# A change to a kernel

A Trainium2 kernel in raw Bass. Each change is traced through the code before it is run; then its result is given, and at the end why.

## The inputs

From the reference program:

~~~python
D_MODEL = 1024
BATCH = 1
SEQ = 512
DEPTH = 2
HEAD_DIM = 64
BLK = 128
NEG = -1e30
RMS_EPS = 1e-6
FOX_HEADS = 8
DIL_HEADS = 8
DIL_BRANCHES = ((128, 1), (512, 4), (2048, 16))
MLA_HEADS = 8
MLA_Q_RANK = 384
MLA_KV_RANK = 256
MLA_NOPE = 64
MLA_ROPE = 32
MLA_V = 64
ROPE_THETA = 10000.0
SWA_Q_HEADS = 8
SWA_KV_HEADS = 2
SWA_WINDOW = 128
N_GROUPS = 4
EXPERTS_PER_GROUP = 8
N_EXPERTS = N_GROUPS * EXPERTS_PER_GROUP
EXPERT_TOPK = 2
D_EXPERT = 256
EVEN_SPLIT = [FOX_HEADS * HEAD_DIM] * 3 + [FOX_HEADS] + [DIL_HEADS * HEAD_DIM] * 3
EVEN_IN = sum(EVEN_SPLIT)
EVEN_MIX = (FOX_HEADS + DIL_HEADS) * HEAD_DIM
ODD_SPLIT = [MLA_Q_RANK, MLA_KV_RANK, MLA_ROPE, SWA_Q_HEADS * HEAD_DIM, SWA_KV_HEADS * HEAD_DIM, SWA_KV_HEADS * HEAD_DIM]
ODD_IN = sum(ODD_SPLIT)
ODD_MIX = MLA_HEADS * MLA_V + SWA_Q_HEADS * HEAD_DIM
N_EVEN = (DEPTH + 1) // 2
N_ODD = DEPTH // 2
kernel_name = "hybrid_fox_dilated_mla_swa_hmoe"
F32 = jnp.float32
_drawn_inputs = setup_inputs
def setup_inputs(seed: int = 0) -> dict:
    key = jax.random.key(seed)
    ks = jax.random.split(key, 24)
    def nrm(k, shape, scale):
        return scale * jax.random.normal(k, shape, F32)
    def gain(k, shape):
        return 1.0 + 0.01 * jax.random.normal(k, shape, F32)
    return {
        "x": nrm(ks[0], (BATCH, SEQ, D_MODEL), 1.0),
        "attn_norm": gain(ks[1], (DEPTH, D_MODEL)),
        "ffn_norm": gain(ks[2], (DEPTH, D_MODEL)),
        "final_norm": gain(ks[3], (D_MODEL,)),
        "e_w_in": nrm(ks[4], (N_EVEN, D_MODEL, EVEN_IN), D_MODEL ** -0.5),
        "e_b_f": jax.random.uniform(ks[5], (N_EVEN, FOX_HEADS), F32, 1.0, 4.0),
        "e_w_out": nrm(ks[6], (N_EVEN, EVEN_MIX, D_MODEL), EVEN_MIX ** -0.5),
        "o_w_in": nrm(ks[7], (N_ODD, D_MODEL, ODD_IN), D_MODEL ** -0.5),
        "o_q_norm": gain(ks[8], (N_ODD, MLA_Q_RANK)),
        "o_kv_norm": gain(ks[9], (N_ODD, MLA_KV_RANK)),
        "o_w_uq": nrm(ks[10], (N_ODD, MLA_Q_RANK, MLA_HEADS * (MLA_NOPE + MLA_ROPE)), MLA_Q_RANK ** -0.5),
        "o_w_ukv": nrm(ks[11], (N_ODD, MLA_KV_RANK, MLA_HEADS * (MLA_NOPE + MLA_V)), MLA_KV_RANK ** -0.5),
        "o_sinks": nrm(ks[12], (N_ODD, SWA_Q_HEADS), 1.0),
        "o_w_out": nrm(ks[13], (N_ODD, ODD_MIX, D_MODEL), ODD_MIX ** -0.5),
        "moe_w_group": nrm(ks[14], (DEPTH, D_MODEL, N_GROUPS), D_MODEL ** -0.5),
        "moe_b_group": nrm(ks[15], (DEPTH, N_GROUPS), 0.01),
        "moe_w_router": nrm(ks[16], (DEPTH, D_MODEL, N_EXPERTS), D_MODEL ** -0.5),
        "moe_b_router": nrm(ks[17], (DEPTH, N_EXPERTS), 0.01),
        "moe_w_gate": nrm(ks[18], (DEPTH, N_GROUPS, EXPERTS_PER_GROUP, D_MODEL, D_EXPERT), D_MODEL ** -0.5),
        "moe_w_up": nrm(ks[19], (DEPTH, N_GROUPS, EXPERTS_PER_GROUP, D_MODEL, D_EXPERT), D_MODEL ** -0.5),
        "moe_w_down": nrm(ks[20], (DEPTH, N_GROUPS, EXPERTS_PER_GROUP, D_EXPERT, D_MODEL), D_EXPERT ** -0.5),
    }
def setup_inputs(seed=0):
    import zlib
    import numpy as np
    out = dict(_drawn_inputs(seed))
    spreads = {}
    factors = {'final_norm': 36.074,
     'o_q_norm': 5.558,
     'o_kv_norm': 4.512,
     'moe_b_group': 3.225,
     'o_sinks': 8.0}
    for name, (base, spread) in spreads.items():
        noise = np.random.default_rng([zlib.crc32(name.encode()), seed]).standard_normal(out[name].shape)
        drawn = base * np.exp(spread * noise) if base else spread * noise
        out[name] = __import__('jax').numpy.asarray(drawn.astype(out[name].dtype))
    for name, factor in factors.items():
        out[name] = (out[name] * factor).astype(out[name].dtype)
    return out
~~~

## The kernel

This version passes the check below. Parts that the changes do not touch are left out, as marked.

~~~python
import concourse.bass as bass
from concourse import mybir
from contextlib import ExitStack
import numpy as np
DM, S, C = 1024, 512, 4
KD = DM // 128
H, HD = 8, 64
NE, DE, SLOTS = 32, 256, 64
QR, KVR, NOPE, ROPE = 384, 256, 64, 32
OOB = 1 << 20
BIG = 1e30
MAXOV = (2 * S - 1) // SLOTS
C_ID, C_TRI, C_ONE, C_CAUSAL, C_DIL, C_SWA = 0, 128, 256, 384, 896, 1408
C_IOTA, C_TOK, C_OOB, C_THR, C_EPS, C_RANK = 1664, 1696, 1712, 1713, 1720, 1721
C_END = 1721 + 128
# ... lines 16 to 56 left out
def trunk(nc, x, attn_norm, ffn_norm, final_norm, e_w_in, e_b_f, e_w_out, o_w_in, o_q_norm, o_kv_norm,
# ... lines 58 to 69 left out
    ewin_v = e_w_in.rearrange("a (k p) n -> p (a k) n", p=128)
# ... lines 71 to 74 left out
    FOX0, ZF0, DIL0 = 0, 3 * fw, 3 * fw + H
# ... lines 76 to 93 left out
    with ctx:
        def sb(name, shape, dt=f32):
            return ctx.enter_context(nc.sbuf_tensor(name, shape, dt))
        def sem(name):
            return ctx.enter_context(nc.semaphore(name))
        h = sb("h", [128, C, DM])
        hnT = sb("hnT", [128, KD, S])
        Q = sb("Q", [128, H, S])
# ... lines 102 to 104 left out
        W = [sb(f"W{i}", [128, 4096]) for i in range(4)]
        D = [sb(f"D{i}", [128, 2048]) for i in range(4)]
        P = sb("P", [128, 2, 1280])
        PT = sb("PT", [128, 1280])
        cst = sb("cst", [128, C_END])
        nm = sb("nm", [128, 8])
        den = sb("den", [128, 8])
        rden = sb("rden", [128, 8])
        esink = sb("esink", [128, 8])
        sinks = sb("sinks", [128, 2 * H])
        ssq = sb("ssq", [128, 8])
        rstd = sb("rstd", [128, 8])
# ... lines 117 to 126 stand in the diff
        flatK = K[:, :, :].rearrange("p h s -> p (h s)")
        flatV = V[:, :, :].rearrange("p c s -> p (c s)")
        gain = P[:, 0, 0:DM]
        eps = cst[:, C_EPS:C_EPS + 1]
# ... lines 131 to 136 left out
        wr = flatV[:, 1024:1312].rearrange("p (k n) -> p k n", k=KD)
# ... lines 138 to 160 left out
        rank_hot = P[:, 0, 0:1024].rearrange("p (n r) -> p n r", n=2 * C)
        facts = PT[:, 0:1024].rearrange("p (n q e) -> p n q e", n=2 * C, q=4)
        R = P[:, 1, :]
        def r(at, *dims):
            n = int(np.prod(dims))
            v = R[:, at:at + n]
            if len(dims) == 2:
                v = v.rearrange("p (a b) -> p a b", a=dims[0])
            if len(dims) == 3:
                v = v.rearrange("p (a b c) -> p a b c", a=dims[0], b=dims[1])
            return v
        lg, gmax, gexp, gsum = r(0, 4, 36), r(144, 4), r(148, 4, 4), r(164, 4)
        gw, gpick, gmin, goh, gpen = r(168, 4), r(172, 4, 4), r(188, 4), r(192, 4, 4), r(208, 4, 4)
# ... lines 174 to 180 stand in the diff
        rpos = [r(1156, 4), r(1160, 4)]
        rslot = [r(736, 4), r(740, 4)]
        extra, ends = R[0:1, 1164:1196], R[0:1, 1196:1228]
        oe, ostart = R[0:1, 1228:1243], R[0:1, 1243:1258]
        ovbig = [P[0:1, 0, 0:480], P[0:1, 0, 480:960]]
        s_const = sem("const_loaded")
        s_heads = sem("head_constants_loaded")
        s_x = [sem(f"x_loaded{c}") for c in range(C)]
        s_small = sem("small_loaded")
        s_ld = [sem(f"tile_loaded{i}") for i in range(4)]
        s_gain = sem("gain_loaded")
        s_sq = sem("squares_summed")
        s_sqrt = sem("root_taken")
        s_hn = sem("normed_rows")
        s_nt = sem("norm_transposed")
        s_ntA = sem("norm_t_out_act")
        s_ntV = sem("norm_t_out_dve")
# ... lines 198 to 225 left out
        s_lg = sem("router_logits")
# ... lines 227 to 230 left out
        s_facts = sem("slot_facts")
        s_slots = sem("slots_filled")
        s_idx = sem("expert_indices")
        s_ncell = sem("further_tiles_listed")
# ... lines 235 to 239 left out
        s_gu = sem("gate_up_done")
# ... lines 241 to 244 left out
        s_y = sem("down_done")
# ... lines 246 to 250 left out
        s_yld = [sem(f"expert_rows_loaded{c}") for c in range(C)]
# ... lines 252 to 257 left out
        def tile_ready(n):
            return 48 * (n // 4 + 1)
        def last_read(n):
# ... lines 261 to 264 left out
            if n < T_ODD:
                return s_y, n - T_MOE[0] + 1
            if n < T_ODD + 6:
                return s_pj, (28, 30, 34, 36, 44, 52)[n - T_ODD]
# ... lines 269 to 277 stand in the diff
            def load_cols(n, src, c0, width):
# ... lines 279 to 289 stand in the diff
                for s in range(4):
                    slot_free(T_MOE[lay] + s)
                    load_expert(lay, s, s, s_ld[s])
# ... lines 293 to 300 stand in the diff
                n_over = sp.value_load(ncells[0:1, 0:1], min_val=0, max_val=MAXOV)
                with sp.If(n_over > 0):
                    sp.wait_ge(s_y, NE * (lay + 1))
                    with sp.Fori(0, n_over) as o:
                        ex = sp.value_load(ncells[0:1, bass.ds(o + 1, 1)], min_val=0, max_val=NE - 1)
                        rk = sp.value_load(ncells[0:1, bass.ds(o + (1 + MAXOV), 1)], min_val=1, max_val=7)
                        sp.wait_ge(o_["out"], o + 2)
                        load_expert(lay, ex, 0, o_["loaded"])
                        tv = tab_dram[lay].rearrange("(r e) w -> r (e w)", e=NE)
                        for half in range(2):
                            sp.dma_start(orec[64 * half:64 * half + 64, :],
                                         tv[bass.ds(sp.snap(rk * SLOTS), SLOTS), bass.ds(sp.snap(ex * 4), 4)])\
# ... lines 313 to 326 stand in the diff
            for k in range(3):
                dst = W[(T_ODD + 4) % 4][:, 0:3072].rearrange("p (k h n) -> p k h n", k=3, h=H)
                sp.dma_start(dst[:, k, :, 0:96],
                             o_w_uq[0, 128 * k:128 * k + 128, :].rearrange("p (h n) -> p h n", h=H))\
                  .then_inc(s_ld[(T_ODD + 4) % 4], 16)
            slot_free(T_ODD + 5)
            sp.dma_start(W[(T_ODD + 5) % 4][:, 0:2048].rearrange("p (k n) -> p k n", k=2),
                         o_w_ukv.rearrange("a (k p) n -> p (a k) n", p=128)).then_inc(s_ld[(T_ODD + 5) % 4], 48)
# ... lines 335 to 338 left out
            for c in range(C):
                sp.wait_ge(s_hn, 16 + c + 1)
                sp.dma_start(out[0, 128 * c:128 * c + 128, :], hn_row[:, c, :]).then_inc(s_out, 16)
            sp.wait_ge(s_out, 16 * C)
        @block.gpsimd
        def _(pool):
# ... lines 345 to 347 left out
            def then(ins):
                order[0] += 1
                ins.then_inc(s_pl, 1)
# ... lines 351 to 364 stand in the diff
                               const_aug[2:4, 0:kv_heads * S]).then_inc(s_aug, 16)
            def routing(lay):
                pool.wait_ge(s_oga, 8 * lay + 1)
                pool.dma_start(wr[:, :, 0:4], moe_w_group[lay].rearrange("(k p) n -> p k n", p=128)).then_inc(s_small, 16)
                pool.dma_start(wr[:, :, 4:36], moe_w_router[lay].rearrange("(k p) n -> p k n", p=128)).then_inc(s_small, 16)
                pool.dma_start(rbias[:, 0:4], moe_b_group[lay:lay + 1, :].partition_broadcast(128)
                               .rearrange("a b n -> a (b n)")).then_inc(s_small, 16)
                pool.dma_start(rbias[:, 4:36], moe_b_router[lay:lay + 1, :].partition_broadcast(128)
                               .rearrange("a b n -> a (b n)")).then_inc(s_small, 16)
# ... lines 374 to 377 left out
            def gather(lay, dst, idx_col, done):
                pool.indirect_dma_start(out=dst, out_offset=None, in_=hn_dram[lay],
                                        in_offset=bass.IndirectOffsetOnAxis(ap=idx_col, axis=0),
                                        bounds_check=last_half_row, oob_is_err=False).then_inc(done, 16)
            def scatter(lay, src, idx_col, done):
                pool.indirect_dma_start(out=y_dram[lay],
                                        out_offset=bass.IndirectOffsetOnAxis(ap=idx_col, axis=0),
                                        in_=src, in_offset=None,
                                        bounds_check=last_result, oob_is_err=False).then_inc(done, 16)
            def expert_rows(lay):
                base = NE * lay
                pool.wait_ge(s_idx, lay + 1)
                pool.wait_ge(s_hnst, 64 * (lay + 1))
                for s in range(4):
# ... lines 392 to 397 stand in the diff
                with pool.Fori(0, NE - 7, 4) as e0:
                    for s in range(4):
# ... lines 400 to 408 left out
                for s in range(4):
                    e = NE - 4 + s
                    scatter_first(e, s, slice(e, e + 1))
                    pool.wait_ge(s_ib, 64 * lay + 4 + 2 * (NE - 4) + s + 1)
# ... lines 413 to 415 left out
            def further_tiles(lay):
                o_ = ov[lay]
                pool.wait_ge(s_ncell, lay + 1)
                n_over = pool.value_load(ncells[0:1, 0:1], min_val=0, max_val=MAXOV)
                with pool.If(n_over > 0):
# ... lines 421 to 425 left out
                    for kc in range(2 * C):
                        pool.indirect_dma_start(out=tab_dram[lay],
                                                out_offset=bass.IndirectOffsetOnAxis(ap=slot[:, kc:kc + 1], axis=0),
                                                in_=rec[:, 4 * kc:4 * kc + 4], in_offset=None,
                                                bounds_check=S * NE - 1, oob_is_err=False).then_inc(o_["table"], 16)
# ... lines 431 to 440 left out
                        hold(3).then_inc(o_["out"], 1)
            def load_expert_rows(lay):
# ... lines 443 to 449 stand in the diff
            alibi_rows(H)
            pool.wait_ge(s_zfv, 5)
# ... lines 452 to 455 left out
            pool.dma_start(Q[65:66, :, :].rearrange("p h s -> p (h s)"), const_aug[2:3, :]).then_inc(s_aug, 16)
            pool.dma_start(Q[64:65, :, :].rearrange("p h s -> p (h s)"), c_dram[1:2, :]).then_inc(s_aug, 16)
            pool.dma_start(K[65:66, :, :].rearrange("p h s -> p (h s)"), c_dram[0:1, :]).then_inc(s_aug, 16)
            pool.wait_ge(s_tr, 4 * 2 * H)
            load_gain(1)
# ... lines 461 to 467 stand in the diff
            pool.wait_ge(s_nt, 8 * 3)
            alibi_rows(2)
            pool.wait_ge(s_tr, 4 * 3 * H)
            pool.dma_start(qkv_gain[:, 0:QR], o_q_norm[0:1, :].partition_broadcast(128)
                           .rearrange("a b n -> a (b n)")).then_inc(s_small, 16)
            pool.dma_start(qkv_gain[:, QR:QR + KVR], o_kv_norm[0:1, :].partition_broadcast(128)
                           .rearrange("a b n -> a (b n)")).then_inc(s_small, 16)
            pool.dma_start(qrot, const_qrot).then_inc(s_small, 16)
            pool.dma_start(P[:, 0, 1152:1280], const_krot).then_inc(s_small, 16)
            t = T_ODD + 4
            pool.wait_ge(s_ld[t % 4], tile_ready(t))
            uq = W[t % 4][:, 0:3072].rearrange("p (kh n) -> p kh n", n=128)
            nc.gpsimd.tensor_copy(uq[:, :, 96:112], uq[:, :, 80:96]).then_inc(s_perm, 1)
            nc.gpsimd.tensor_copy(uq[:, :, 112:128], uq[:, :, 64:80]).then_inc(s_perm, 1)
            pool.wait_ge(s_tr, 4 * 4 * H)
            load_gain(3)
# ... lines 484 to 490 stand in the diff
            pe.wait_ge(s_const, 16)
            group = [0]
            def group_start():
# ... lines 494 to 496 left out
                    pe.wait_ge(s_pjV, g - 1)
                group[0] += 1
# ... lines 499 to 505 stand in the diff
                        if c or v:
                            pe.wait_ge((s_ntA, s_ntV)[half], 4 * v + c)
                        for kk in range(4):
                            k = 4 * half + kk
# ... lines 510 to 522 stand in the diff
                                                start=(k == 0), stop=(k == KD - 1))
                    last.then_inc(s_pj, 1)
            def project_rows(n, c0, width, per_group):
                w = w_tile(n)
                pe.wait_ge(s_ld[n % 4], tile_ready(n))
                for c in range(C):
# ... lines 529 to 531 left out
                    for k in range(KD):
                        last = nc.tensor.matmul(b[:, at:at + width], hnT[:, k, 128 * c:128 * c + 128],
                                                w[:, k, c0:c0 + width], start=(k == 0), stop=(k == KD - 1))
                    if c % per_group == per_group - 1:
                        last.then_inc(s_pj, 1)
# ... lines 537 to 546 left out
            def transposes(f, u):
                g = H * f + u
                pe.wait_ge(s_nrm, 4 * g + 4)
                for j in range(4):
                    if g:
                        pe.wait_ge((s_teA, s_teV)[j % 2], 2 * g - 1 + j // 2)
                    for a, i in enumerate(q_chunks(f, j)):
                        at = p_col(f, i) + 128 * (j - FIRST_KEY[f][i])
                        last = nc.tensor.transpose(bank[pt_bank[j]][:, 128 * a:128 * a + 128],
                                                   P[:, u % 2, at:at + 128], ident)
                    last.then_inc(s_tr, 1)
            def pair_outputs(f, u):
# ... lines 559 to 563 left out
                for j in range(4):
                    pe.wait_ge((s_teA, s_teV)[j % 2], 2 * (g + 1) + j // 2 + 1)
                    n = 128 * len(q_chunks(f, j))
                    for a in range(2):
                        vc = 64 * (u // 4) if f == SWA else 64 * (u + a)
                        last = nc.tensor.matmul(bank[5][64 * a:64 * a + 64, 128 * j:128 * j + n],
                                                V[:, j, vc:vc + 64], PTs[a][:, pt_col(f, j):pt_col(f, j) + n],
                                                start=(j == 0), stop=(j == 3), skip_group_check=True)
                last.then_inc(s_pv, 1)
# ... lines 573 to 587 left out
            def mixer_out(lay, n0):
                pe.wait_ge(s_oev, 8 * (lay + 1))
                for half in range(2):
                    n = n0 + half
                    pe.wait_ge(s_ld[n % 4], tile_ready(n))
                    for c in range(C):
                        g = 8 * lay + 4 * half + c
                        if g >= 2:
                            pe.wait_ge(s_oga, g - 1)
                        for k in range(KD):
                            last = nc.tensor.matmul(bank[g % 2][:, :], oT[:, k, 128 * c:128 * c + 128],
# ... lines 599 to 610 stand in the diff
                        nc.tensor.matmul(bank[7][:, 32 * c:32 * c + 32], ones, ohs[:, cc, :],
                                         start=(cc == 0), stop=False)
                    nc.tensor.matmul(bank[7][:, 32 * c:32 * c + 32], tri, ohs[:, c, :], start=(c == 0), stop=True)
# ... lines 614 to 621 stand in the diff
                last.then_inc(s_slots, 1)
            def transpose_rows(e2, src):
                for k in range(4):
                    last = nc.tensor.transpose(bank[e2][:, 128 * k:128 * k + 128],
                                               src.rearrange("p (x k) -> p k x", k=4)[:, k, :], ident)
                return last
            def gate_up(e2, w):
                for half in range(2):
                    for k in range(4):
# ... lines 631 to 634 left out
                        last = nc.tensor.matmul(bank[2 + e2][64:128, 0:256], xt, w[:, 2048 + at:2304 + at],
                                                start=first, stop=end)
                return last
            def hidden_transposes(e2):
                for c in range(2):
                    last = nc.tensor.transpose(bank[4][:, 128 * c:128 * c + 128],
                                               hid[e2].rearrange("p (x c) -> p c x", c=2)[:, c, :], ident)
                return last
            def down(e2, d):
                for c in range(2):
                    nc.tensor.matmul(bank[5 + e2][0:64, :], hT[e2][:, 64 * c:64 * c + 64],
                                     d[:, 1024 * c:1024 * c + 512], start=(c == 0), stop=(c == 1))
                    last = nc.tensor.matmul(bank[5 + e2][64:128, :], hT[e2][:, 64 * c:64 * c + 64],
                                            d[:, 1024 * c + 512:1024 * c + 1024], start=(c == 0), stop=(c == 1))
                return last
            def experts(lay):
# ... lines 651 to 653 left out
                def step(e, s, more, wait_out=True):
                    e2 = s % 2
                    pe.wait_ge(s_ld[s], e * 12 + (tile_ready(t0 + s) - 12 * s))
                    pe.wait_ge(s_xte, e + (base + 1))
                    gate_up(e2, W[s]).then_inc(s_gu, 1)
# ... lines 659 to 668 left out
                    down(e2, D[s]).then_inc(s_y, 1)
# ... lines 670 to 676 left out
            def further_tiles(lay):
                o_ = ov[lay]
                pe.wait_ge(s_ncell, lay + 1)
                n_over = pe.value_load(ncells[0:1, 0:1], min_val=0, max_val=MAXOV)
                with pe.If(n_over > 0):
                    with pe.Fori(0, n_over) as o:
# ... lines 683 to 686 left out
                        gate_up(0, W[0]).then_inc(o_["gu"], 1)
                        pe.wait_ge(o_["hid"], o + 1)
                        hidden_transposes(0).then_inc(o_["ht"], 1)
                        pe.wait_ge(o_["hte"], o + 1)
# ... lines 691 to 702 stand in the diff
            for n in range(3, 5):
                project_features(n, 4)
            first_scores(FOX, 20, 80)
            project_rows(5, 0, 512, 1)
# ... lines 707 to 713 stand in the diff
            norm_transposes(2)
            norm_ready(2)
            project_features(T_ODD, 4)
            project_features(T_ODD + 1, 1)
# ... lines 718 to 722 left out
            for c in range(C):
# ... lines 724 to 727 left out
                for k in range(4):
                    last = nc.tensor.transpose(bank[3][:, 128 * k:128 * k + 128], cq_row[:, c, 128 * k:128 * k + 128], ident)
                last.then_inc(s_lt, 1)
# ... lines 731 to 736 left out
            for hh in range(H):
                b = group_start()
                for k in range(3):
                    last = nc.tensor.matmul(b[:, :], uq[:, k, hh, :], hnT[:, k, :], start=(k == 0), stop=(k == 2))
                last.then_inc(s_pj, 1)
            t = T_ODD + 5
            pe.wait_ge(s_ld[t % 4], tile_ready(t))
            ukv = W[t % 4][:, 0:2048].rearrange("p (k h n) -> p k h n", k=2, h=H)
            for pair in range(4):
                b = group_start()
                for k in range(2):
                    for a in range(2):
                        last = nc.tensor.matmul(b[64 * a:64 * a + 64, :], ukv[:, k, 2 * pair + a, 0:64],
                                                hnT[:, 3 + k, :], start=(k == 0), stop=(k == 1))
                last.then_inc(s_pj, 1)
            first_scores(MLA, 48, 112)
            for c in range(C):
                b = group_start()
                for k in range(2):
                    last = nc.tensor.matmul(b[:, :].rearrange("p (h n) -> p h n", h=H),
                                            hnT[:, 3 + k, 128 * c:128 * c + 128], ukv[:, k, :, 64:128],
                                            start=(k == 0), stop=(k == 1))
                last.then_inc(s_pj, 1)
# ... lines 760 to 766 stand in the diff
        @block.scalar
        def _(act):
            order = [0]
            group = [0]
            def then(ins):
                order[0] += 1
                ins.then_inc(s_av, 1)
                act.wait_ge(s_av, order[0])
            def chunk_ready(v, c):
                if v == 0:
                    return s_x[c], 16
                if v % 2:
# ... lines 779 to 784 stand in the diff
                    nc.scalar.activation(junk, h[:, c, :], ACT.Square, accum_out=ssq[:, c:c + 1]).then_inc(s_sq, 1)
                    act.wait_ge(s_sq, n)
                    nc.scalar.activation(rstd[:, c:c + 1], ssq[:, c:c + 1], ACT.Sqrt, scale=1.0 / DM, bias=eps[:, 0:1])\
                      .then_inc(s_sqrt, 1)
            def norm_out(v):
                for c in range(C):
                    act.wait_ge(s_nt, 8 * v + 2 * c + 1)
                    nc.scalar.activation(hnT[:, 0:4, 128 * c:128 * c + 128],
                                         bank[3][:, :].rearrange("p (k t) -> p k t", k=4), ACT.Copy).then_inc(s_ntA, 1)
# ... lines 794 to 798 left out
            def features_out(dst, scale, heads):
                for hh in range(0, heads, 2):
                    b = next_group()
                    nc.scalar.activation(dst[0:64, hh, :], b[0:64, :], ACT.Copy, scale=scale).then_inc(s_pjA, 1)
# ... lines 803 to 844 left out
            def silu(e2, done):
                nc.scalar.activation(sil[e2][64:128, :], bank[2 + e2][0:64, 0:256], ACT.Silu).then_inc(done, 1)
            def hidden_out(e2, done):
                nc.scalar.activation(hT[e2].rearrange("p (c t) -> p c t", c=2),
                                     bank[4][:, 0:256].rearrange("p (c t) -> p c t", c=2)[:, :, 64:128],
                                     ACT.Copy).then_inc(done, 1)
            def experts(lay):
                base = NE * lay
                with act.Fori(0, NE, 2) as e:
                    for e2 in range(2):
                        act.wait_ge(s_gu, e + (base + e2 + 1))
# ... lines 856 to 858 left out
            def further_tiles(lay):
                o_ = ov[lay]
                act.wait_ge(s_ncell, lay + 1)
                n_over = act.value_load(ncells[0:1, 0:1], min_val=0, max_val=MAXOV)
                with act.If(n_over > 0):
                    with act.Fori(0, n_over) as o:
                        act.wait_ge(o_["gu"], o + 1)
# ... lines 866 to 877 stand in the diff
            attention(DIL)
            features_out(Q, -0.125, H)
            features_out(K, 1.0, H)
# ... lines 881 to 913 left out
            nc.scalar.activation(rstd[:, :], ssq[:, :], ACT.Sqrt).then_inc(s_lrt, 1)
# ... lines 915 to 933 left out
        def _(dve):
            order = [0]
            group = [0]
            def then(ins):
                order[0] += 1
                ins.then_inc(s_dv, 1)
                dve.wait_ge(s_dv, order[0])
            def norm_chunk(v, c):
                dve.wait_ge(s_sqrt, 4 * v + c + 1)
                then(nc.vector.reciprocal(rstd[:, c:c + 1], rstd[:, c:c + 1]))
                if c == 0:
                    dve.wait_ge(s_gain, 16 * (v + 1))
                nc.vector.scalar_tensor_tensor(hn_row[:, c, :], h[:, c, :], rstd[:, c:c + 1], gain,
                                               ALU.mult, ALU.mult).then_inc(s_hn, 1)
# ... lines 948 to 959 left out
            def features_out(dst, scale, heads):
                for hh in range(1, heads, 2):
                    b = next_group()
                    nc.vector.tensor_scalar(dst[0:64, hh, :], b[64:128, :], scale, None, ALU.mult).then_inc(s_pjV, 1)
# ... lines 964 to 980 left out
            def normalise(f, u):
                for i in range(4):
# ... lines 983 to 987 left out
                    ins = nc.vector.reciprocal(rden[:, b % 8:b % 8 + 1], d)
                then(ins)
                for i in range(4):
                    b = 4 * (H * f + u) + i
                    blk = P[:, u % 2, p_col(f, i):p_col(f, i) + LEN[f][i]]
                    nc.vector.tensor_scalar(blk, blk, rden[:, b % 8:b % 8 + 1], None, ALU.mult).then_inc(s_nrm, 1)
# ... lines 994 to 1026 left out
            def first_at(value, best, score, at_best, onehot):
                n = value.shape[2]
                bb = best.unsqueeze(2).to_broadcast([128, C, n])
                io = iota[:, 0:n].unsqueeze(1).to_broadcast([128, C, n])
                then(nc.vector.tensor_tensor(score, value, bb, ALU.is_ge))
                then(nc.vector.scalar_tensor_tensor(score, score, -64.0, io, ALU.mult, ALU.add))
                then(nc.vector.tensor_reduce(at_best, score, X, ALU.min))
# ... lines 1034 to 1040 stand in the diff
                then(nc.vector.tensor_reduce(gmax, glog, X, ALU.max))
                nc.vector.tensor_tensor(gexp, glog, gmax.unsqueeze(2).to_broadcast([128, C, 4]), ALU.subtract)\
                  .then_inc(s_rsub, 1)
                first_at(glog, gmax, gpick, gmin, goh)
                then(nc.vector.tensor_scalar(gpen, goh, BIG, -BIG, ALU.mult, ALU.add))
                e4 = em[0].rearrange("p c (g e) -> p c g e", g=4)
                then(nc.vector.tensor_tensor(e4, lg[:, :, 4:36].rearrange("p c (g e) -> p c g e", g=4),
                                             goh.unsqueeze(3).to_broadcast([128, C, 4, 8]), ALU.mult))
# ... lines 1049 to 1055 left out
                nc.vector.tensor_tensor(ohs, oh[0], oh[1], ALU.add).then_inc(s_oh, 1)
# ... lines 1057 to 1063 left out
                for k in range(2):
# ... lines 1065 to 1069 left out
                    ins = nc.vector.tensor_tensor(part[:, :, 2, :], oh[k],
                                                  wgt[:, k, :].unsqueeze(2).to_broadcast([128, C, NE]), ALU.mult)
                ins.then_inc(s_facts, 1)
                dve.wait_ge(s_rank, lay + 1)
                rank = bank[7][:, 0:128].rearrange("p (c n) -> p c n", c=C)
                for k in range(2):
                    ins = nc.vector.tensor_tensor(pick[k], rank, oh[k], ALU.mult)
                then(ins)
                for k in range(2):
# ... lines 1079 to 1088 stand in the diff
                nc.vector.tensor_copy(recv.bitcast(f32)[:, :, 2:4],
                                      wgt.rearrange("p k c -> p (k c)").unsqueeze(2).to_broadcast([128, 8, 2]))
                for k in range(2):
                    ins = nc.vector.scalar_tensor_tensor(rslot[k], rpos[k], float(NE), emin[k], ALU.mult, ALU.add)
                then(ins)
# ... lines 1094 to 1120 left out
                nc.vector.tensor_copy(ncells[:, 1 + MAXOV:1 + 2 * MAXOV], ostart).then_inc(s_ncell, 1)
            def indices(gather_idx, scatter_idx, records, done):
                half = cst[:, C_OOB:C_OOB + 1]
                nc.vector.tensor_scalar(gather_idx, records[:, :, 0], half, -float(OOB), ALU.add, ALU.add)
                nc.vector.tensor_scalar(scatter_idx, records[:, :, 1], half, -float(OOB), ALU.add, ALU.add)\
                  .then_inc(done, 1)
            def hidden(e2, weight, done):
                nc.vector.scalar_tensor_tensor(hid[e2][64:128, :], bank[2 + e2][64:128, 0:256], weight,
                                               sil[e2][64:128, :], ALU.mult, ALU.mult).then_inc(done, 1)
            def experts(lay):
# ... lines 1131 to 1133 left out
                def step(e, e2, wcol, more, scattered):
# ... lines 1135 to 1139 left out
                    dve.wait_ge(s_y, e + (base + 1))
# ... lines 1141 to 1165 left out
            def add_expert_rows(lay):
                for c in range(C):
# ... lines 1168 to 1185 stand in the diff
            then(nc.vector.memset(zf[1], 0.0))
            nc.vector.tensor_tensor_scan(zf[2], zf[0], zf[1], 0.0, ALU.add, ALU.add).then_inc(s_zfv, 1)
            dve.wait_ge(s_zfv, 4)
            nc.vector.tensor_scalar(zf[3], zf[2], -1.0, None, ALU.mult).then_inc(s_zfv, 1)
            features_out(K, 1.0, H)
# ... lines 1191 to 1219 left out
            dve.wait_ge(s_small, 144)
# ... lines 1221 to 1229 left out
            nc.vector.tensor_scalar(ssq[:, 4:8], ssq[:, 4:8], 1.0 / KVR, 1e-6, ALU.mult, ALU.add).then_inc(s_lms, 1)
            dve.wait_ge(s_lrt, 1)
            then(nc.vector.reciprocal(rstd[:, :], rstd[:, :]))
            def latent_out(c):
                dve.wait_ge(s_lt, 2 * c + 2)
                nc.vector.tensor_copy(hnT[:, 4, 128 * c:128 * c + 128], bank[4][:, 0:128])
                nc.vector.tensor_copy(K[64:128, :, 128 * c:128 * c + 128],
                                      bank[4][64:128, 128:256].unsqueeze(1).to_broadcast([64, H, 128])).then_inc(s_ltV, 1)
            for c in range(C):
                nc.vector.scalar_tensor_tensor(cq_row[:, c, 0:QR], cq_row[:, c, 0:QR], rstd[:, c:c + 1],
                                               qkv_gain[:, 0:QR], ALU.mult, ALU.mult)
                nc.vector.scalar_tensor_tensor(cq_row[:, c, QR:QR + KVR], cq_row[:, c, QR:QR + KVR], rstd[:, 4 + c:5 + c],
                                               qkv_gain[:, QR:QR + KVR], ALU.mult, ALU.mult).then_inc(s_lrow, 1)
# ... lines 1243 to 1245 left out
            for hh in range(H):
                b = next_group()
                nc.vector.tensor_tensor(Q[64:128, hh, :], b[64:128, :], qrot[64:128, :], ALU.mult).then_inc(s_pjV, 1)
# ... lines 1249 to 1273 left out
~~~

## The check

Each version is built for the chip and then run in the instruction-level simulator with its race detector on. The run must end, and the outputs must be finite and agree with the reference within bounds. A version can fail by a data race, a semaphore race, a deadlock, NaN or inf, wrong values, a read of memory that it has not written, or a refusal by the build. The simulator fills memory that was never written with NaN and refuses most reads of bytes that still belong to an earlier tile.

## Change 1, to the kernel above

~~~diff
--- before.py
+++ after.py
@@ -117,10 +117,9 @@
         ncells = sb("ncells", [1, 32], i32)
         turn = sb("turn", [1, 4])
         bf_sb = sb("bf_sb", [8, 1])
+        warm = sb("warm", [1, 4])
         bank = [ctx.enter_context(nc.psum_tensor(f"bank{i}", [128, 512], f32)) for i in range(8)]
         ident = cst[:, C_ID:C_ID + 128]
-        ones = cst[:, C_ONE:C_ONE + 128]
-        tri = cst[:, C_TRI:C_TRI + 128]
         iota = cst[:, C_IOTA:C_IOTA + 32]
         hn_row = Q[:, :, :].rearrange("p h s -> p (h s)").rearrange("p (c d) -> p c d", c=C)
         flatQ = Q[:, :, :].rearrange("p h s -> p (h s)")
@@ -174,7 +173,9 @@
         em = [r(224, 4, 32), r(352, 4, 32)]
         pick = [r(480, 4, 32), r(608, 4, 32)]
         oh = [facts[:, 0:C, 3, :], facts[:, C:2 * C, 3, :]]
-        ohs = r(992, 4, 32)
+        ohs = r(992, 64).bitcast(mybir.dt.bfloat16).rearrange("p (c e) -> p c e", c=C)
+        tri_ones = P[:, 0, 1024:1152].bitcast(mybir.dt.bfloat16)
+        tri, ones = tri_ones[:, 0:128], tri_ones[:, 128:256]
         emax = [r(1120, 4), r(1124, 4)]
         emin = [r(1128, 4), r(1132, 4)]
         ed, esum, einv, wgt = r(1136, 4), r(1140, 4), r(1144, 4), r(1148, 2, 4)
@@ -269,9 +270,10 @@
             return s_og, 8 + 4 * (n - T_ODD - 5)
         @block.sync
         def _(sp):
-            sp.dma_start(cst[:, :], const_table).then_inc(s_const, 16)
             for c in range(C):
                 sp.dma_start(h[:, c, :], x[0, 128 * c:128 * c + 128, :]).then_inc(s_x[c], 16)
+                if c == 0:
+                    sp.dma_start(cst[:, :], const_table).then_inc(s_const, 16)
             def slot_free(n):
                 if n >= 4:
                     sp.wait_ge(*last_read(n - 4))
@@ -279,11 +281,13 @@
                 slot_free(n)
                 dst = W[n % 4][:, :].rearrange("p (k n) -> p k n", k=KD)
                 sp.dma_start(dst[:, :, 0:width], src[:, :, c0:c0 + width]).then_inc(s_ld[n % 4], 48)
-            def load_expert(lay, w, s, done):
+            def load_expert(lay, w, s, done, down_free=None):
                 for v, at in ((wg_v[lay], 0), (wu_v[lay], 2048)):
                     dst = W[s][:, at:at + 2048].rearrange("p (h x) -> p h x", h=2)
                     sp.dma_start(dst, v[bass.ds(w, 1), :, :, :].rearrange("a p h x -> (a p) h x"))\
                       .then_inc(done, 16)
+                if down_free is not None:
+                    sp.wait_ge(s_y, down_free)
                 sp.dma_start(D[s][:, :], wd_v[lay][bass.ds(w, 1), :, :].rearrange("a p x -> (a p) x"))\
                   .then_inc(done, 16)
             def experts(lay):
@@ -293,8 +297,9 @@
                 with sp.Fori(4, NE - 3, 4) as e:
                     for s in range(4):
                         w = sp.snap(e + s)
-                        sp.wait_ge(s_y, e + (NE * lay + s - 3))
-                        load_expert(lay, w, s, s_ld[s])
+                        used = e + (NE * lay + s - 3)
+                        sp.wait_ge(s_gu, used)
+                        load_expert(lay, w, s, s_ld[s], used)
             def further_tiles(lay):
                 o_ = ov[lay]
                 sp.wait_ge(s_ncell, lay + 1)
@@ -313,14 +318,20 @@
                               .then_inc(o_["records"], 16)
                     sp.wait_ge(o_["out"], n_over + 2)
                     sp.sem_inc(s_slot0, 1)
+            sp.wait_ge(s_gain, 16)
+            for half in range(2):
+                sp.dma_start(W[0][:, :].rearrange("p (k n) -> p k n", k=KD)[:, :, 256 * half:256 * half + 256],
+                             ewin_v[:, :, DIL0 + 256 * half:DIL0 + 256 * half + 256]).then_inc(s_ld[0], 16 + 16 * half)
             for n, c0 in enumerate(EVEN_COLS):
-                load_cols(n, ewin_v, c0, 512)
+                if n:
+                    load_cols(n, ewin_v, c0, 512)
             for half in range(2):
                 load_cols(6 + half, ewout_v, 512 * half, 512)
             experts(0)
             further_tiles(0)
             load_cols(T_ODD, owin_v, QS0, 512)
             load_cols(T_ODD + 1, owin_v, KS0, 256)
+            sp.wait_ge(s_yld[C - 1], 16)
             load_cols(T_ODD + 2, owin_v, 0, 512)
             load_cols(T_ODD + 3, owin_v, 512, 160)
             slot_free(T_ODD + 4)
@@ -351,14 +362,15 @@
                 pool.wait_ge(s_pl, order[0])
             def hold(at=1):
                 return nc.gpsimd.tensor_tensor(turn[:, at:at + 1], turn[:, 0:1], turn[:, 0:1], ALU.add)
+            def load_gain(v):
+                src = (attn_norm[0:1, :], ffn_norm[0:1, :], attn_norm[1:2, :], ffn_norm[1:2, :],
+                       final_norm.rearrange("(a n) -> a n", a=1))[v]
+                pool.dma_start(gain, src.partition_broadcast(128).rearrange("a b n -> a (b n)")).then_inc(s_gain, 16)
+            load_gain(0)
             then(nc.gpsimd.memset(turn[:, :], 0.0))
             pool.dma_start(sinks[:, 0:H], o_sinks[0:1, :].partition_broadcast(128).rearrange("a b n -> a (b n)")
                            ).then_inc(s_heads, 16)
             pool.dma_start(bf_sb[:, :], e_b_f.rearrange("a n -> n a")).then_inc(s_heads, 16)
-            def load_gain(v):
-                src = (attn_norm[0:1, :], ffn_norm[0:1, :], attn_norm[1:2, :], ffn_norm[1:2, :],
-                       final_norm.rearrange("(a n) -> a n", a=1))[v]
-                pool.dma_start(gain, src.partition_broadcast(128).rearrange("a b n -> a (b n)")).then_inc(s_gain, 16)
             def alibi_rows(kv_heads):
                 pool.dma_start(Q[64:66, :, :].rearrange("p h s -> p (h s)"), const_aug[0:2, :]).then_inc(s_aug, 16)
                 pool.dma_start(K[64:66, 0:kv_heads, :].rearrange("p h s -> p (h s)"),
@@ -392,6 +404,8 @@
                     nc.gpsimd.tensor_copy(ibuf[:, s:s + 1], gidx[:, s:s + 1]).then_inc(s_ib, 1)
                     pool.wait_ge(s_ib, 64 * lay + s + 1)
                     gather(lay, Xg[s], ibuf[:, s:s + 1], s_g[s])
+                pool.wait_ge(s_ncell, lay + 1)
+                load_gain(2 * lay + 2)
                 def scatter_first(e, s, col):
                     pool.wait_ge(s_ye, e + (base + 1))
                     nc.gpsimd.tensor_copy(ibuf[:, 4 + s:5 + s], sidx[:, col]).then_inc(s_ib, 1)
@@ -443,7 +457,6 @@
                 for c in range(C):
                     pool.dma_start(y_in[c], y_dram[lay].rearrange("(s f) d -> s (f d)", f=4)
                                    [128 * c:128 * c + 128, :]).then_inc(s_yld[c], 16)
-            load_gain(0)
             pool.dma_start(zf_w, ewin_v[:, :, ZF0:ZF0 + H]).then_inc(s_small, 16)
             then(nc.gpsimd.memset(K[64:128, :, :], 0.0))
             pool.wait_ge(s_nt, 8)
@@ -461,7 +474,6 @@
             routing(0)
             expert_rows(0)
             further_tiles(0)
-            load_gain(2)
             load_expert_rows(0)
             pool.wait_ge(s_yadd, C)
             then(nc.gpsimd.memset(K[64:128, 0:2, :], 0.0))
@@ -484,7 +496,6 @@
             routing(1)
             expert_rows(1)
             further_tiles(1)
-            load_gain(4)
             load_expert_rows(1)
         @block.tensor
         def _(pe):
@@ -499,7 +510,16 @@
                 return bank[6 + g % 2]
             def w_tile(n):
                 return W[n % 4][:, :].rearrange("p (k n) -> p k n", k=KD)
+            def router_logits(v, c):
+                pe.wait_ge(s_ntA, 4 * v + c + 1)
+                pe.wait_ge(s_ntV, 4 * v + c + 1)
+                for k in range(KD):
+                    last = nc.tensor.matmul(bank[6][:, 36 * c:36 * c + 36], hnT[:, k, 128 * c:128 * c + 128],
+                                            wr[:, k, :], start=(k == 0), stop=(k == KD - 1))
+                last.then_inc(s_lg, 1)
             def norm_transposes(v):
+                if v % 2:
+                    pe.wait_ge(s_small, (80, 208)[v // 2])
                 for c in range(C):
                     pe.wait_ge(s_hn, 4 * v + c + 1)
                     for half in range(2):
@@ -510,13 +530,19 @@
                             last = nc.tensor.transpose(bank[3 + half][:, 128 * kk:128 * kk + 128],
                                                        hn_row[:, c, 128 * k:128 * k + 128], ident)
                         last.then_inc(s_nt, 1)
+                    if v % 2 and c:
+                        router_logits(v, c - 1)
+                if v % 2:
+                    router_logits(v, C - 1)
             def norm_ready(v):
                 pe.wait_ge(s_ntA, 4 * v + 4)
                 pe.wait_ge(s_ntV, 4 * v + 4)
             def project_features(n, blocks):
                 w = w_tile(n)
-                pe.wait_ge(s_ld[n % 4], tile_ready(n))
+                pe.wait_ge(s_ld[n % 4], 16 if n == 0 else tile_ready(n))
                 for fb in range(blocks):
+                    if n == 0 and fb == 2:
+                        pe.wait_ge(s_ld[0], tile_ready(0))
                     b = group_start()
                     for k in range(KD):
                         last = nc.tensor.matmul(b[:, :], w[:, k, 128 * fb:128 * fb + 128], hnT[:, k, :],
@@ -599,12 +625,6 @@
                                                     w_tile(n)[:, k, :], start=(k == 0), stop=(k == KD - 1))
                         last.then_inc(s_og, 1)
             def routing(lay):
-                pe.wait_ge(s_small, (80, 208)[lay])
-                for c in range(C):
-                    for k in range(KD):
-                        last = nc.tensor.matmul(bank[6][:, 36 * c:36 * c + 36], hnT[:, k, 128 * c:128 * c + 128],
-                                                wr[:, k, :], start=(k == 0), stop=(k == KD - 1))
-                last.then_inc(s_lg, 1)
                 pe.wait_ge(s_oh, lay + 1)
                 for c in range(C):
                     for cc in range(c):
@@ -614,8 +634,9 @@
                 for c in range(C):
                     last = nc.tensor.matmul(bank[7][:, 128:160], ones, ohs[:, c, :], start=(c == 0), stop=(c == C - 1))
                 last.then_inc(s_rank, 1)
-                pe.wait_ge(s_facts, 2 * lay + 2)
                 for n in range(2 * C):
+                    if n % C == 0:
+                        pe.wait_ge(s_facts, 3 * lay + 2 + n // C)
                     last = nc.tensor.matmul(bank[6][:, 0:128], rank_hot[:, n, :],
                                             facts[:, n, :, :].rearrange("p q e -> p (q e)"),
                                             start=(n == 0), stop=(n == 2 * C - 1))
@@ -691,12 +712,12 @@
                         down(0, D[0]).then_inc(o_["y"], 1)
             norm_transposes(0)
             norm_ready(0)
+            project_features(0, 4)
             pe.wait_ge(s_small, 16)
             for k in range(KD):
                 last = nc.tensor.matmul(bank[5][0:8, :], zf_w[:, k, :], hnT[:, k, :], start=(k == 0), stop=(k == KD - 1))
             last.then_inc(s_zf, 1)
-            for n in range(2):
-                project_features(n, 4)
+            project_features(1, 4)
             first_scores(DIL, 8, 32)
             project_rows(2, 0, 512, 1)
             attention(DIL, 12)
@@ -707,7 +728,6 @@
             attention(FOX, 24)
             mixer_out(0, 6)
             norm_transposes(1)
-            norm_ready(1)
             routing(0)
             experts(0)
             further_tiles(0)
@@ -760,7 +780,6 @@
             attention(MLA, 52)
             mixer_out(1, T_ODD + 6)
             norm_transposes(3)
-            norm_ready(3)
             routing(1)
             experts(1)
             further_tiles(1)
@@ -779,6 +798,8 @@
                     return s_oga, 8 * (v // 2) + 5 + c
                 return s_yadd, 4 * (v // 2 - 1) + 1 + c
             def norm(v):
+                if v % 2 == 0:
+                    nc.scalar.activation(warm[:, v // 2:v // 2 + 1], eps[0:1, 0:1], ACT.Sqrt)
                 for c in range(C):
                     n = 4 * v + c + 1
                     act.wait_ge(*chunk_ready(v, c))
@@ -866,12 +887,13 @@
                         silu(0, o_["sil"])
                         act.wait_ge(o_["ht"], o + 1)
                         hidden_out(0, o_["hte"])
+            act.wait_ge(s_const, 16)
             norm(0)
             norm_out(0)
+            features_out(Q, -0.125, H)
             act.wait_ge(s_zfv, 2)
             then(nc.scalar.activation(zf[2], zf[1], ACT.Exp))
             nc.scalar.activation(zf[1], zf[2], ACT.Ln, bias=1.0).then_inc(s_zfa, 1)
-            features_out(Q, -0.125, H)
             features_out(K, 1.0, H)
             first_exps(DIL)
             rows_out()
@@ -1034,7 +1056,8 @@
                 then(nc.vector.tensor_tensor(onehot, score, at_best.unsqueeze(2).to_broadcast([128, C, n]),
                                              ALU.is_equal))
             def routing(lay):
-                dve.wait_ge(s_lg, lay + 1)
+                nc.vector.tensor_copy(tri_ones, cst[:, C_TRI:C_ONE + 128])
+                dve.wait_ge(s_lg, C * (lay + 1))
                 then(nc.vector.tensor_tensor(lg, bank[6][:, 0:144].rearrange("p (c n) -> p c n", c=C),
                                              rbias.unsqueeze(1).to_broadcast([128, C, 36]), ALU.add))
                 glog = lg[:, :, 0:4]
@@ -1079,10 +1102,10 @@
                     ins = nc.vector.tensor_reduce(rpos[k], pick[k], X, ALU.add)
                 then(ins)
                 for k in range(2):
-                    ins = nc.vector.tensor_tensor(rank_hot[:, C * k:C * k + C, :],
+                    nc.vector.tensor_tensor(rank_hot[:, C * k:C * k + C, :],
                                                   cst[:, C_RANK:C_RANK + 128].unsqueeze(1).to_broadcast([128, C, 128]),
-                                                  rpos[k].unsqueeze(2).to_broadcast([128, C, 128]), ALU.is_equal)
-                ins.then_inc(s_facts, 1)
+                                                  rpos[k].unsqueeze(2).to_broadcast([128, C, 128]), ALU.is_equal)\
+                      .then_inc(s_facts, 1)
                 recv = rec.rearrange("p (n w) -> p n w", w=4)
                 ids = cst[:, C_TOK:C_TOK + 16].rearrange("p (w n) -> p n w", w=2)
                 nc.vector.tensor_copy(recv[:, :, 0:2], ids)
@@ -1168,18 +1191,20 @@
                     dve.wait_ge(s_yld[c], 16 * (lay + 1))
                     then(nc.vector.tensor_tensor(h[:, c, :], h[:, c, :], y_in[c][:, 0:DM], ALU.add))
                     nc.vector.tensor_tensor(h[:, c, :], h[:, c, :], y_in[c][:, DM:2 * DM], ALU.add).then_inc(s_yadd, 1)
-                    norm_chunk(2 * lay + 2, c)
+                    if c:
+                        norm_chunk(2 * lay + 2, c - 1)
+                norm_chunk(2 * lay + 2, C - 1)
             dve.wait_ge(s_const, 16)
-            dve.wait_ge(s_heads, 32)
-            nc.vector.tensor_scalar(sinks[:, H:2 * H], sinks[:, 0:H], -1.0, None, ALU.mult)
             for c in range(C):
                 norm_chunk(0, c)
                 norm_out(0, c)
+            features_out(Q, -0.125, H)
+            dve.wait_ge(s_heads, 32)
+            nc.vector.tensor_scalar(sinks[:, H:2 * H], sinks[:, 0:H], -1.0, None, ALU.mult)
             dve.wait_ge(s_zf, 1)
             nc.vector.tensor_scalar(zf[0], bank[5][0:8, :], bf_sb[:, 0:1], None, ALU.add).then_inc(s_zfv, 1)
             dve.wait_ge(s_zfv, 1)
             nc.vector.scalar_tensor_tensor(zf[1], zf[0], -1.0, zf[0], ALU.mult, ALU.min).then_inc(s_zfv, 1)
-            features_out(Q, -0.125, H)
             dve.wait_ge(s_zfa, 1)
             nc.vector.scalar_tensor_tensor(zf[0], zf[0], 0.0, zf[1], ALU.min, ALU.subtract).then_inc(s_zfv, 1)
             dve.wait_ge(s_zfv, 3)
~~~

### Trace

1. The hunks in order.
 - Allocations: `warm` [1,4] added, fp32 `ones`/`tri` removed.
 - `ohs` becomes bf16 in R 992:1056; `tri_ones` is bf16 in P row 0, columns 1024:1152.
 - sync start: `cst` load moves behind x chunk 0.
 - `load_expert` gains `down_free`; the loop waits `s_gu`, then `s_y` before D.
 - Tile 0 is loaded as two halves into W[0] on `s_ld[0]`, +16 and +32, after `s_gain`; a wait on `s_yld[C-1]` is added.
 - gpsimd: `load_gain(0)` first; `load_gain(2*lay+2)` moves behind an `s_ncell` wait.
 - tensor: `router_logits` is interleaved into transposes (bank 6, `s_lg`); tile 0 waits 16, then 48; `s_facts` waits change; the zf matmul moves; `norm_ready` is dropped for v=1,3.
 - scalar: warm Sqrt, `s_const` wait, Q features before zf.
 - vector: `tri_ones` copy, `s_lg` at C*(lay+1), `s_facts` per k, delayed `norm_chunk`, late `s_heads`.

2. bf16 operands. `r(992, 64)` is 64 fp32 words, 128 bf16, viewed [4,32]. `tri_ones` is 128 words, 256 bf16; its source `cst[:, C_TRI:C_ONE + 128]` is columns 128:384, also 256 wide. So tri is 0:128 and ones 128:256. Both matmul operands are bf16; one-hot sums are 0 or 1, exact in bf16, and counts accumulate in fp32 PSUM. Does the PE read tri before the copy? The copy precedes the DVE `s_oh` increment on the same queue, and PE waits `s_oh` at lay+1. Rank_hot ends at column 1024, krot starts at 1152, so neither overlaps. Closed on the printed lines.

3. Start of sync. x chunk 0 and `cst` have their own semaphores. ACT reads `eps` in warm after `act.wait_ge(s_const, 16)`; PE and DVE wait on it as well. `warm` columns are 0, 1, 2 for v = 0, 2, 4, inside [1,4], and nobody reads them. Closed.

4. Expert loads. For e=4, s=0, lay=0, `used` is 1: gate_up of expert 0 is done, then W[0] may be refilled; D[0] waits s_y 1. For e=16, s=2 the value is 15, expert 14, the previous user of slot 2. For e=28, s=3, it is 28, expert 27. Layer 1 adds 32 to each. Could PE wait for a D load that needs a later `down`? PE wants expert e+4's 48 units only after four steps, and each step contains its `down(...).then_inc(s_y, 1)`; the remaining order inside the step is left out. The three increments of one load are waited on only as a complete 48. No cycle appears.

5. Tile 0, the first load into W[0]. The lines are:
 `for half in range(2): sp.dma_start(...256 * half...).then_inc(s_ld[0], 16 + 16 * half)`.
 Half 0 adds 16 and half 1 adds 32. Nothing stands between the two starts, so both are in flight. The total is 48, agreeing with `tile_ready(0)` = 48*(0//4+1).
 PE reads with `pe.wait_ge(s_ld[n % 4], 16 if n == 0 else tile_ready(n))`, runs fb=0 and fb=1 on columns 0:256, and at fb=2 waits for 48.
 Question: does `s_ld[0] >= 16` mean that half 0 has landed?
 The Trainium skill, "DMA: Bandwidth & Descriptors", says the participating engines finish independently and each posts its own increment, that completion is not FIFO per issuing engine, and that two DMAs in flight on one semaphore let a wait pass before the earlier one has fully landed.
 By hand: half 0 at 10 of 16 plus half 1 with 6 engine increments gives 16, and so does half 1 finishing first with 32. In either case the wait opens while some of columns 0:256 may be unwritten. The matmul `w[:, k, 128*fb:...]` for fb=0 then reads bytes a DMA is still writing.
 Is there another order that closes it? The PE's preceding waits are norm transposes, `s_ntA`, `s_ntV` and `s_const`. They depend on x, gain and cst, not on W[0]. The `sp.wait_ge(s_gain, 16)` precedes both halves and orders nothing between them. So nothing closes this one: the wait at 16 can be met by different increments.

6. Later waits on `s_ld[0]`. The next load into W[0] is tile 4, held by `slot_free(4)` on the last read of tile 0, which lies beyond the 48 wait. Only the 16 wait is ambiguous.

7. Other DMA semaphores in the printed code. `s_x[c]` and `s_yld[c]` are one per chunk; `s_heads` is waited at the total 32; `s_small` at 16 has only zf_w outstanding, since routing's loads follow much later waits; 80, 144 and 208 are full totals. The partial wait of step 5 is thus unlike these uses.

8. Gain moves. `load_gain(0)` is Pool's first DMA and P is otherwise untouched. `load_gain(2*lay+2)` writes P row 0, columns 0:1024. Rank_hot is read by PE before `s_slots`, and Pool has passed `s_idx`; ovbig is DVE's and precedes `s_ncell`. Other views of row 0 and the call site of the `s_ncell` producer are partly left out. No fault is printed.

9. Router. `s_small` at 80 or 208 depends on Pool loads gated by `s_oga` 8*lay+1, issued before PE needs them. `router_logits(v,c)` waits both evacuations at 4v+c+1, so for v=1 they are 5..8. Four `s_lg` increments per layer match 4 and 8. Each start on bank 6 follows the previous chunk's completed group, so cleared bits harm nothing. The final pair of waits replaces `norm_ready`.

10. `s_facts` now rises three per layer: facts, rank_hot k=0, k=1. PE waits 2 at n=0 and 3 at n=4; layer 1 waits 5 and 6. Each covers the rows read.

11. Reordering. PE, ACT and DVE all place Q features before zf, so the groups advance alike. In `add_expert_rows`, c=1 adds and then `norm_chunk(…,0)`; ACT needs only s_yadd 1 for that root. The wait `s_yld[C-1]` at 16 depends on Pool after further_tiles(0), which sync has already served. No deadlock.

12. Weighing. The arithmetic, bf16 views and reordered waits hold on the printed lines. Step 5's intermediate wait is present from the first tile, on every schedule, as a wait that increments of either in-flight DMA can satisfy. A data race on W[0] is its consequence. The forecast is that the detector reports the semaphore race on `s_ld[0]`.

Verdict before the run: it fails with a semaphore race (chance of passing: 10 in 100).

### Result

The version failed with a semaphore race.

~~~text
SemaphoreRace: PE (I-942) waits for semaphore $107 tile_loaded0 >= 16, which can be met by SP (I-58) (incremented it to 16) and also by SP (I-59) (incremented it to 48): on hardware the wait may pass after either.
~~~

## Trying a fix

Step 5 found it: PE's wait for `tile_loaded0` >= 16 is met by SP (I-58), half 0, or SP (I-59), half 1, which the message counts to 48. Half 0 needs its own semaphore. Half 1 then adds 48 alone, keeping `tile_ready(0)` and later counts.

~~~diff
--- before.py
+++ after.py
@@ -190,4 +190,5 @@
         s_small = sem("small_loaded")
         s_ld = [sem(f"tile_loaded{i}") for i in range(4)]
+        s_half0 = sem("first_half_loaded")
         s_gain = sem("gain_loaded")
         s_sq = sem("squares_summed")
@@ -322,5 +323,6 @@
             for half in range(2):
                 sp.dma_start(W[0][:, :].rearrange("p (k n) -> p k n", k=KD)[:, :, 256 * half:256 * half + 256],
-                             ewin_v[:, :, DIL0 + 256 * half:DIL0 + 256 * half + 256]).then_inc(s_ld[0], 16 + 16 * half)
+                             ewin_v[:, :, DIL0 + 256 * half:DIL0 + 256 * half + 256])\
+                  .then_inc(*((s_half0, 16), (s_ld[0], 48))[half])
             for n, c0 in enumerate(EVEN_COLS):
                 if n:
@@ -540,5 +542,5 @@
             def project_features(n, blocks):
                 w = w_tile(n)
-                pe.wait_ge(s_ld[n % 4], 16 if n == 0 else tile_ready(n))
+                pe.wait_ge(*((s_half0, 16) if n == 0 else (s_ld[n % 4], tile_ready(n))))
                 for fb in range(blocks):
                     if n == 0 and fb == 2:
~~~

`s_half0` has one producer and one wait at its full 16, so feature blocks 0 and 1 read landed columns. Block 2 still waits for 48 on `s_ld[0]`, now all from half 1, and tile 4 still reaches 96. The two halves may still overlap in flight. One more semaphore is needed, with the full total left out. The main risk is a fault in the reordered gain, router or expert loads that this race hid. Chance of passing: 85 in 100.

The patched version passed the check.

The run confirms that the race on `s_ld[0]` is gone and that no other fault shows in the check; the patched version was not run on a chip. It is a cure: `s_half0` at 16 comes from half 0 alone, and `s_ld[0]` at 48 from half 1 alone. The split load, its overlap and the early start of blocks 0 and 1 are kept, for one more semaphore. The other hunks passed together; none was tested alone.

## Why change 1 failed

The deciding rule is that a wait for a count proves a given DMA only if no other unordered increment can supply that count. It comes from the check's race detector, and the Trainium skill's page "DMA: Bandwidth & Descriptors" gives the hardware's reason for it. In the starting kernel `load_cols` brought in tile 0 with one DMA that added 48, and PE waited for all 48. By that page a chip could be harmed too: the first matmuls could read columns of `W[0]` that have not landed (not run).

The trace in hindsight. The forecast before the first run was right. Step 5 decided it by asking whether `s_ld[0] >= 16` proves that half 0 has landed, and step 12 ranked it first. Besides the ways that step 5 lists, half 1 raises by 32, and the DMA page says that the sequencer adds the excess above 16, so that part too can help to meet the wait.

Steps 4 and 8 rested partly on left-out lines, the rest of the PE step and the place of the `s_ncell` producer. The patched version keeps those changes unaltered and passes, which settles their doubts for the check only.

To carry over. When several DMAs raise one semaphore, as when a load is split so that a consumer can start early, check whether each wait value can be reached only by the DMAs it stands for. An increment that the wait does not count is safe if it is ordered after the wait or after the increments that the wait counts. Two DMAs in flight with no such order support only a wait for their full total.
